# A change to a kernel

A Trainium2 kernel in raw Bass. Each change is traced through the code before it is run; then its result is given, and at the end why.

## The inputs

From the reference program:

~~~python
D_MODEL = 1024
BATCH = 1
SEQ = 256
DEPTH = 1
CHUNK = 64
N_HEADS = 8
HEAD_DIM = 64
ATTN_WIDTH = N_HEADS * HEAD_DIM
N_IDX_HEADS = 4
IDX_DIM = 64
TOPK_MAX = 256
Q_BLOCK = 128
POOL_WINDOWS = (2, 4, 8, 16)
N_POOL_GROUPS = 4
POOL_WIDTH = 512
POOL_GROUP = POOL_WIDTH // N_POOL_GROUPS
N_BRANCHES = 2
PEER_HEADS = 8
PEER_QDIM = 128
PEER_HALF = PEER_QDIM // 2
N_KEYS = 128
N_EXPERTS = N_KEYS * N_KEYS
PEER_TOPK = 16
TOKEN_BLOCK = 128
EPS = 1e-6
IN_SIZES = (ATTN_WIDTH, HEAD_DIM, HEAD_DIM, N_IDX_HEADS * IDX_DIM, IDX_DIM, N_IDX_HEADS, POOL_WIDTH, N_BRANCHES * D_MODEL)
IN_WIDTH = sum(IN_SIZES)
D_RNN = 1344
RNN_BLOCKS = 16
RNN_BLOCK_W = D_RNN // RNN_BLOCKS
RNN_CONV_W = 4
LRU_C = 8.0
N_HEADS_2 = 16
N_KV = 4
GROUP = N_HEADS_2 // N_KV
CMP_LEN = 32
CMP_STRIDE = 16
CMP_HIDDEN = 128
SEL_LEN = 64
N_SELECT = 16
WINDOW = 512
Q_BLOCK_2 = 64
D_FF = 3 * D_MODEL
FFN_CONV_W = 3
NEG = -1e30
FORCE = 1e6
_drawn_inputs = setup_inputs
def setup_inputs(seed=0):
    out = dict(first_inputs(seed))
    for name, value in second_inputs(seed + 1).items():
        if name != "x":
            out[name + "_2"] = value
    return out
def setup_inputs(seed=0):
    import zlib
    import numpy as np
    out = dict(_drawn_inputs(seed))
    spreads = {}
    factors = {'g_norm1': 2.867,
     'g_q': 8.0,
     'g_k': 8.0,
     'g_ik': 4.374,
     'norm1_g_2': 6.183,
     'rg_b_a_2': 25.105,
     'rg_b_x_2': 8.0,
     'q_norm_g_2': 8.0,
     'k_cmp_norm_g_2': 46.894,
     'k_slc_norm_g_2': 8.0,
     'k_win_norm_g_2': 8.0,
     'cmp_pe_k_2': 8.0,
     'cmp_pe_v_2': 22.74,
     'norm2_g_2': 13.347,
     'ffn_conv_b_2': 13.43,
     'rnn_conv_b_2': 3.92}
    for name, (base, spread) in spreads.items():
        noise = np.random.default_rng([zlib.crc32(name.encode()), seed]).standard_normal(out[name].shape)
        drawn = base * np.exp(spread * noise) if base else spread * noise
        out[name] = jnp.asarray(drawn.astype(out[name].dtype))
    for name, factor in factors.items():
        out[name] = (out[name] * factor).astype(out[name].dtype)
    return out
~~~

## The kernel

This version passes the check below. Parts that the changes do not touch are left out, as marked.

~~~python
from contextlib import ExitStack
import numpy as np
import concourse.bass as bass
from concourse import mybir
from concourse.alu_op_type import AluOpType as ALU
ACT = mybir.ActivationFunctionType
F32 = mybir.dt.float32
F32R = mybir.dt.float32r
U32 = mybir.dt.uint32
AX_X = mybir.AxisListType.X
P = 128
S = 256
T = S // P
D = 1024
KC = D // P
NB = 512
BLK = KC * NB
QUARTERS = 4
QUARTER = BLK // QUARTERS
RING = 4
EPS = 1e-6
HD = 64
MASKED = -1e30
BARRED = -1e38
TAKEN = -3e38
# ... lines 26 to 33 left out
NSEL = 64
ADA_B = 6 * D // NB
ADA_DVE = 10
PH, NK, TOPK = 8, 128, 16
SLOTS = PH * TOPK
I2_PER = 4
U_BLOCKS = NK // I2_PER
RB, RW = 16, 84
R_BLOCKS = 2 * RB // QUARTERS
GATES = 48
# ... lines 44 to 47 left out
NCMP, CSTEP, CLEN = 15, 16, 32
FF = 3072
FT = FF // P
F_B = FF // NB
_COLS = [("cT", 8), ("g1", 8), ("g2", 8), ("bada", 48), ("gain1", 8), ("spool", 4), ("n1", 8), ("n2", 8),
         ("gainq", 1), ("gainks", 1), ("gainkw", 1), ("gainkc", 1), ("pek", 16), ("pev", 16),
         ("ffw", 3 * 2 * FT), ("ffb", 2 * FT), ("ba", RB), ("bx", RB), ("lam", RB), ("cw", 4 * RB), ("cb", RB)]
COL = {}
# ... lines 56 to 59 left out
NCOL = _at
def plan():
    order = [f"ada{j}" for j in range(4)]
    for i in range(Z1B):
        order += [f"in{i}"] + [f"ada{j}" for j in [i + 3] if 4 <= j < ADA_DVE]
    order += [f"ada{j}" for j in range(ADA_DVE, ADA_B)]
    order += ["up_attn", "up_pool", "out0", "out1", "pq0", "pq1"]
    order += [f"u{m}" for m in range(U_BLOCKS)] + [f"v{m}" for m in range(U_BLOCKS)]
    order += [f"r{i}" for i in range(R_BLOCKS)] + ["z0", "z1", "rgate"] + [f"z{i}" for i in range(2, Z2B)]
    order += ["cmp"] + [f"ro{i}" for i in range(4)] + ["ao0", "ao1", "oo0", "oo1"]
    for f in range(F_B):
        order += [f"fg{f}", f"fv{f}"]
    return order + [f"dn{i}" for i in range(6)]
ORDER = plan()
AT = {n: i for i, n in enumerate(ORDER)}
N_QUARTERS = QUARTERS * len(ORDER)
PAIRED = {f"in{i}": f"ada{i + 3}" for i in range(Z1B) if 4 <= i + 3 < ADA_DVE}
def quarter_no(name, q):
    if name in PAIRED:
        return QUARTERS * AT[name] + 2 * q
    if name in PAIRED.values():
        return QUARTERS * (AT[name] - 1) + 2 * q + 1
    return QUARTERS * AT[name] + q
NAME_AT = {quarter_no(n, q): n for n in ORDER for q in range(QUARTERS)}
SPLIT = [NAME_AT[b].rstrip("0123456789") in ("in", "pq", "u", "v", "r", "z", "ro", "fg", "fv",
                                                "dn") for b in range(N_QUARTERS)]
def nth_split(b):
    return sum(SPLIT[i] for i in range(b % RING, b + 1, RING))
def build_program(nc, a, out):
    ctx = ExitStack()
    with ctx:
        names = {}
        def sem(name):
            if name not in names:
                names[name] = ctx.enter_context(nc.semaphore(name))
            return names[name]
        def sb(name, shape, dt=F32):
            return ctx.enter_context(nc.sbuf_tensor(name, shape, dt))
        class Pair(tuple):
            def __getitem__(self, key):
                return Pair(x[key] for x in self)
            def rearrange_all(self, inner):
                return Pair(x.rearrange("p (c n) -> p c n", n=inner) for x in self)
        region = sb("region", [P, NK * S])
        ring = sb("ring", [P, RING, QUARTER])
        high = sb("high", [P, RING, QUARTER], F32R)
        low = sb("low", [P, RING, QUARTER], F32R)
        X = sb("X", [P, T, D])
        hTh = sb("hTh", [P, KC, S], F32R)
        hTl = sb("hTl", [P, KC, S], F32R)
        ident = sb("ident", [P, P])
        iota = sb("iota", [P, P])
        ones = sb("ones", [P, P])
        cols = sb("cols", [P, NCOL])
        slotT = sb("slotT", [P, 3, S])
        adaT = sb("adaT", [P, 48])
        tiny = sb("tiny", [P, 64])
        PS = ctx.enter_context(nc.psum_tensor("PS", [P, 8, NB], F32))
        def col(name, i=0, n=P):
            o = COL[name][0] + i
            return cols[0:n, o:o + 1]
        def carve(start):
            at = [start]
            def take(*shape):
                n = int(np.prod(shape))
                v = region[:, at[0]:at[0] + n]
                at[0] += n
                assert at[0] <= NK * S, at[0]
                if len(shape) == 2:
                    v = v.rearrange("p (a b) -> p a b", a=shape[0])
                if len(shape) == 3:
                    v = v.rearrange("p (a b c) -> p a b c", a=shape[0], b=shape[1])
                if len(shape) == 4:
                    v = v.rearrange("p (a b c d) -> p a b c d", a=shape[0], b=shape[1], c=shape[2])
                return v
            return take
# ... lines 136 to 139 left out
        Z = take(T, Z1B * NB)
# ... lines 141 to 144 left out
        SK = take(PH, NK)
# ... lines 146 to 163 left out
        U_EARLY = 80
        take = carve(U_EARLY * S)
        SX = take(T, 2 * PH, NK)
        EQ = SX.rearrange("p t k n -> p (t k n)")[:, 0:PH * TOPK * TOPK].rearrange(
            "p (h k c) -> p h k c", h=PH, k=TOPK)
        TV = take(T, 2 * PH, TOPK)
        TI = take(T, 2 * PH, TOPK)
        CAND = take(PH, TOPK * TOPK)
        BV = take(T, PH, TOPK)
        BI = take(T, PH, TOPK)
        AB = take(2, PH, TOPK)
        BE = take(T, PH, TOPK)
        gsum = take(2, T * PH)
        SLOT = take(3, T, SLOTS)
        QTP = M1.rearrange("p t d -> p (t d)").rearrange("p (c s) -> p c s", c=KC)
# ... lines 179 to 182 left out
        NSG = take(T, 48)
        XN2 = take(T, D)
        RX = take(RB, S)
        RGT = take(RB, S)
        XC = take(RB, S)
        RT = take(RB, S)
        IT = take(RB, S)
# ... lines 190 to 200 left out
        HID = take(2, P)
        kcmp = take(3, P)
        vcmp = take(HD)
        LC = take(T, S)
        cst = take(4, 32)
        PEB = take(2)
# ... lines 207 to 209 left out
        f2 = take(2, NB)
        PZ = N2
        PZT = CT2
# ... lines 213 to 215 left out
        GV = take(FT, S)
        CG = take(4, S)
        CV = take(4, S)
        XN4 = XN2
        staged = Pair((hTh[:, 0:4, :], hTl[:, 0:4, :]))
# ... lines 221 to 228 left out
        def wait_loaded(eng, name, q):
            b = quarter_no(name, q)
            eng.wait_ge(loaded[b % RING], 16 * (b // RING + 1))
        def wait_split(eng, b, r=0):
            eng.wait_ge(left[b % RING], b // RING + 1 + r)
        def wait_used(eng, name, q=QUARTERS - 1):
            b = quarter_no(name, q)
            if SPLIT[b]:
                eng.wait_ge(multiplied[b % RING], nth_split(b))
            else:
                eng.wait_ge(left[b % RING], b // RING + 1)
        def slot(name, q, inner=NB):
            b = quarter_no(name, q)
            if not SPLIT[b]:
                return ring[:, b % RING, :].rearrange("p (c n) -> p c n", n=inner)
            return parts(b).rearrange_all(inner)
        def parts(b):
            return Pair((high[:, b % RING, :], low[:, b % RING, :]))
        def product(pe, out_, stat, mov, start, stop, **kw):
            if not isinstance(stat, Pair):
                return pe.matmul(out_, stat, mov, start=start, stop=stop, **kw)
            (sh, sl), (mh, ml) = tuple(stat), tuple(mov)
            pe.matmul(out_, sh, mh, start=start, stop=False, **kw)
            pe.matmul(out_, sh, ml, start=False, stop=False, **kw)
            return pe.matmul(out_, sl, mh, start=False, stop=stop, **kw)
        hT = Pair((hTh[:, :, :], hTl[:, :, :]))
        normed1 = Z[:, 0, 0:KC * S].rearrange("p (c s) -> p c s", c=KC)
        normed2 = RX.rearrange("p b s -> p (b s)")[:, 0:KC * S].rearrange("p (c s) -> p c s", c=KC)
        def ada_acc(j):
            return acc[:, j % 2, :] if j < 4 else late_acc[:, j - 4, :]
        def free_slot(name, q, ins):
            b = quarter_no(name, q)
            ins.then_inc((multiplied if SPLIT[b] else left)[b % RING], 1)
        def units1():
            for t in range(T):
                for h in range(H1):
                    lo = HD * (h % 2)
                    yield dict(q=NT1[lo:lo + HD, h // 2, t * P:(t + 1) * P],
                               k=NT1[lo:lo + HD, 4, 0:(t + 1) * P], n=t + 1, mask=bias1[:, t, 0:(t + 1) * P],
                               v=[Z[:, j, V1:V1 + HD] for j in range(t + 1)], gate=None,
                               out=PS[lo:lo + HD, 4 + h // 4, (h // 2 % 2) * S + t * P:(h // 2 % 2) * S + (t + 1) * P],
                               start=True)
        def units2():
            for br, (ko, vo) in enumerate(((0, VS2), (4, VW2))):
                for t in range(T):
                    for h in range(H2):
                        lo, g, hp = HD * (h % 2), h // (H2 // KV), h // 2
                        yield dict(q=QT2[lo:lo + HD, hp, t * P:(t + 1) * P],
                                   k=KT2[lo:lo + HD, ko + g, 0:(t + 1) * P], n=t + 1,
                                   mask=causal[:, t, 0:(t + 1) * P],
                                   v=[Z2[:, j, vo + g * HD:vo + (g + 1) * HD] for j in range(t + 1)],
                                   gate=NSG[:, t, 3 * h + 1 + br:3 * h + 2 + br],
                                   out=PS[lo:lo + HD, 4 + hp // 2, (hp % 2) * S + t * P:(hp % 2) * S + (t + 1) * P],
                                   start=False)
        ATTN = {"a1": (list(units1()), LB1, PT1, asm1), "a2": (list(units2()), LB2, PT2, asm2)}
        block = ctx.enter_context(nc.Block())
        @block.sync
        def _(sp_):
            small = sem("small_loaded")
            quarters = a["stream"].rearrange("b q p n -> (b q) p n")
            def quarter_ap(b):
                return quarters[b]
            sp_.dma_start(X[:, :, :], a["x"].rearrange("(t p) d -> p t d", p=P)).then_inc(small, 16)
            sp_.dma_start(cols[:, :], a["cols"]).then_inc(small, 16)
            sp_.dma_start(ident[:, :], a["consts"][:, 0:P]).then_inc(small, 16)
            sp_.dma_start(ones[:, :], a["consts"][:, 2 * P:3 * P]).then_inc(small, 16)
            for b in range(RING):
# ... lines 296 to 308 left out
        SMALL_ALL, LATER_ALL = 16 * 4, 16 * 5
        @block.tensor
        def _(pe):
            def transposes(tag, src, ready, n_ready):
                pe.wait_ge(sem(ready), n_ready)
                for c in range(KC):
                    for t in range(T):
                        last = pe.transpose(PS[:, c // 2, (c % 2) * S + t * P:(c % 2) * S + (t + 1) * P],
                                            src[:, t, c * P:(c + 1) * P], ident[:, :])
                    if c % 2:
                        last.then_inc(sem(f"{tag}_turned"), 1)
            def ada(j):
                src = ada_acc(j)
                if j in (4, 5):
                    pe.matmul(PS[:, 1 + j, :], ones[:, :], src, start=True, stop=False)
                    last = pe.matmul(PS[:, 1 + j, :], ones[0:1, :], brow[0:1, (j - 4) * NB:(j - 3) * NB],
                                     start=False, stop=True)
                else:
                    for q in range(4):
                        last = pe.matmul(PS[:, 7, 4 * j + q:4 * j + q + 1], src[:, q * P:(q + 1) * P],
                                         ones[:, 0:1], start=True, stop=True)
                last.then_inc(sem("ada_summed"), 1)
            def token_major(name, src, bank, per=2, rows=P, first=True, last=True, inner=NB, c0=0):
                for h in range(QUARTERS):
                    if SPLIT[quarter_no(name, h)]:
# ... lines 334 to 346 left out
            def feature_major(name, q, width, place):
                wait_split(pe, quarter_no(name, q))
                w = slot(name, q, P)
                for c in range(KC):
                    ins = product(pe, place, w[:, c, 0:width], hT[:, c, :], start=(c == 0), stop=(c == KC - 1))
                return ins
            def attention(tag):
                units, LB, PT, asm = ATTN[tag]
                n = len(units)
                def logits(u):
                    x = units[u]
                    if u >= 2:
                        pe.wait_ge(sem(f"{tag}_max"), u - 1)
                    pe.matmul(PS[:, u % 2, 0:x["n"] * P], x["q"], x["k"], start=True,
                              stop=True).then_inc(sem(f"{tag}_logits"), 1)
                def turn(u):
                    x = units[u]
                    pe.wait_ge(sem(f"{tag}_norm"), u + 1)
                    if u >= 2:
                        pe.wait_ge(sem(f"{tag}_kept"), u - 1)
                    for j in range(x["n"]):
                        last = pe.transpose(PS[:, 2 + u % 2, j * P:(j + 1) * P], LB[:, u % 3, j * P:(j + 1) * P],
                                            ident[:, :])
                    last.then_inc(sem(f"{tag}_turned"), 1)
                def values(u):
                    x = units[u]
                    pe.wait_ge(sem(f"{tag}_kept"), u + 1)
                    for j in range(x["n"]):
                        last = pe.matmul(x["out"], x["v"][j], PT[:, u % 3, j, :], start=x["start"] and j == 0,
                                         stop=x["start"] and j == x["n"] - 1, skip_group_check=not x["start"])
                    last.then_inc(sem(f"{tag}_values"), 1)
# ... lines 378 to 444 left out
            for t in range(T):
                for h in range(PH):
                    for p in range(2):
                        last = pe.matmul(PS[:, 4 * t + 2 * (h // 4) + p, (h % 4) * NK:(h % 4 + 1) * NK],
                                         QTP[HD * p:HD * (p + 1), h, t * P:(t + 1) * P],
                                         SK[HD * p:HD * (p + 1), h, :], start=True, stop=True)
                    if h % 4 == 3:
                        last.then_inc(sem("peer_scored"), 1)
            def peer_u(m, r=0):
                b = QUARTERS * AT["u0"] + m
                wait_split(pe, b, 2 * r)
                if m % 2 == 0:
                    pe.wait_ge(sem("u_banks_free"), m // 2 + 1 + 4 * r)
                w = parts(b)
                for c in range(KC):
                    last = product(pe, PS[:, m % 8 // 2, (m % 2) * S:(m % 2 + 1) * S], w[:, c * NK:(c + 1) * NK],
                                   hT[:, c, :], start=(c == 0), stop=(c == KC - 1))
                last.then_inc(multiplied[b % RING], 1)
# ... lines 463 to 466 left out
            for w in range(3):
                for t in range(T):
                    last = pe.transpose(PS[:, 6 + w // 2, (w % 2) * S + t * P:(w % 2) * S + (t + 1) * P],
                                        SLOT[:, w, t, :], ident[:, :])
            last.then_inc(sem("slots_turned"), 1)
            with pe.Fori(U_EARLY // 8, NK // 8) as r:
                for k in range(8):
                    peer_u(k, r)
            def gates(g, r=0):
                pe.wait_ge(sem("first_rows_ready"), g + 1 + 2 * r)
                pe.wait_ge(sem("second_rows_ready"), g + 1 + 2 * r)
                pe.wait_ge(sem("gate_banks_free"), g + 1 + 2 * r)
                for j in range(4):
                    last = pe.matmul(PS[:, g % 2, j * P:(j + 1) * P], onehot[:, 0, g % 2, j, :],
                                     onehot[:, 1, g % 2, j, :], start=True, stop=True)
                last.then_inc(sem("gates_placed"), 1)
            pe.sem_inc(sem("gates_placed"), 1)
            with pe.Fori(0, S // 8) as r:
                for g in range(2):
                    gates(g, r)
            def peer_v(m, r=0, first=False):
                b = QUARTERS * AT["v0"] + m
                wait_split(pe, b, r)
                pe.wait_ge(sem("weights_split"), m + 1 + 4 * r)
                w = parts(b)
                for c in range(KC):
                    last = product(pe, PS[:, 4 + c // 2, (c % 2) * S:(c % 2 + 1) * S], w[:, c * P:(c + 1) * P],
                                   staged[:, m % 4, :], start=first and c % 2 == 0, stop=False,
                                   skip_group_check=True)
                last.then_inc(multiplied[b % RING], 1)
            for k in range(4):
                peer_v(k, first=(k == 0))
            with pe.Fori(0, NK // 4 - 1) as r:
                for k in range(4, 8):
                    peer_v(k, r)
            pe.wait_ge(sem("peer_out_kept"), KC)
            for t in range(T):
                for half in range(2):
                    for c in range(4):
                        last = pe.transpose(PS[:, 2 * t + half, c * P:(c + 1) * P],
                                            normed2[:, 4 * half + c, t * P:(t + 1) * P], ident[:, :])
                    last.then_inc(sem("peer_out_turned"), 1)
            transposes("n3", XN2, "n3_scaled", T)
            pe.wait_ge(sem("n3_split"), 2)
            for i in range(2 * RB):
                name, q = f"r{i // QUARTERS}", i % QUARTERS
                if i >= 4:
                    pe.wait_ge(sem("r_kept"), i - 3)
                ins = feature_major(name, q, RW, PS[0:RW, i % 4, 0:S])
                k = i - (2 * RB - 2)
                if k >= 0:
                    w = slot(name, q, P)
                    for t in range(T):
                        for c in range(KC):
                            ins = product(pe, PS[:, 4, t * HD + k * GATES // 2:t * HD + (k + 1) * GATES // 2],
                                          hT[:, c, t * P:(t + 1) * P], w[:, c, RW:RW + GATES // 2],
                                          start=(c == 0), stop=(c == KC - 1))
                free_slot(name, q, ins)
            def z2(i):
                if i < 2:
                    pe.wait_ge(sem("r_kept"), 2 * RB + T)
                else:
                    pe.wait_ge(sem("z2_kept"), 2 * (i - 1))
                token_major(f"z{i}", hT, lambda t, o: 4 + (2 * i + t) % 4)
# ... lines 531 to 536 left out
            for n in range(RB):
# ... lines 538 to 540 left out
                for k in range(2):
                    last = pe.matmul(PS[0:RW, n % 4, k * S:(k + 1) * S], w[2 * k + n // 8][:, n % 8, :],
                                     XC[0:RW, n, :], start=True, stop=True)
                    if k == 0 and n in (RB // 2 - 1, RB // 2, RB - 1):
                        free_slot("rgate", {RB // 2 - 1: 0, RB // 2: 2, RB - 1: 1}[n], last)
                if n < RB - 1:
# ... lines 547 to 577 left out
            pe.matmul(PS[0:HD, 0, 128:128 + HD], HID[:, 0, 0:HD], w2k, start=True, stop=True)
            pe.matmul(PS[:, 1, 128:128 + HD], HID[:, 1, :], w2v, start=True, stop=True).then_inc(sem("cmp_made"), 1)
            pe.wait_ge(sem("kcmp_normed"), 1)
            pe.transpose(PS[:, 2, 0:HD], kcmp[0:HD, 1, :], ident[0:HD, 0:HD]).then_inc(sem("kcmp_turned"), 1)
            pe.wait_ge(sem("kcmp_kept"), 1)
            for t in range(T):
# ... lines 584 to 622 left out
        def _(act):
            steps = [0]
            def link(ins):
                steps[0] += 1
                ins.then_inc(sem("act_step"), 1)
                act.wait_ge(sem("act_step"), steps[0])
            rounding = [0]
            def round_quarter(b, r=0):
                act.wait_ge(loaded[b % RING], 16 * (b // RING + 1) + 16 * r)
                if nth_split(b) > 1:
                    act.wait_ge(multiplied[b % RING], nth_split(b) - 1 + r)
                act.activation(high[:, b % RING, :], ring[:, b % RING, :],
                               ACT.Copy).then_inc(rounded[b % RING], 1)
            def ahead(name, q=QUARTERS - 1, n=RING - 1):
                while rounding[0] <= min(quarter_no(name, q) + n, N_QUARTERS - 1):
                    if SPLIT[rounding[0]]:
                        round_quarter(rounding[0])
                    rounding[0] += 1
            def wait_product(name, q=QUARTERS - 1):
                ahead(name, q)
                wait_used(act, name, q)
            def sumsq(tag, XN, ready=None, n=0):
                if ready:
                    act.wait_ge(sem(ready), n)
                for t in range(T):
                    act.activation(XN[:, t, :], X[:, t, :], ACT.Square,
                                   accum_out=tiny[:, t:t + 1]).then_inc(sem(f"{tag}_sumsq"), 1)
                act.wait_ge(sem(f"{tag}_meansq"), 1)
                act.activation(tiny[:, 4:4 + T], tiny[:, 2:2 + T], ACT.Sqrt).then_inc(sem(f"{tag}_root"), 1)
            def keep_turned(tag, dst, scale=None, shift=None):
                for c in range(KC // 2):
                    act.wait_ge(sem(f"{tag}_turned"), c // 2 + 1)
                    kw = {}
                    if scale:
                        kw["scale"] = scale(c)
                    if shift:
                        kw["bias"] = shift(c)
                    act.activation(dst[:, c, :], PS[:, c // 2, (c % 2) * S:(c % 2 + 1) * S],
                                   ACT.Identity if kw else ACT.Copy, **kw).then_inc(sem(f"{tag}_kept"), 1)
            def attention(tag, scale):
                units, LB, PT, asm = ATTN[tag]
                n = len(units)
                def kept(u):
                    x = units[u]
                    act.wait_ge(sem(f"{tag}_turned"), u + 1)
                    if u >= 3:
                        act.wait_ge(sem(f"{tag}_values"), u - 2)
                    act.activation(PT[:, u % 3, 0:x["n"], :].rearrange("p j q -> p (j q)"),
                                   PS[:, 2 + u % 2, 0:x["n"] * P], ACT.Copy).then_inc(sem(f"{tag}_kept"), 1)
                for u in range(n + 2):
                    if u < n:
# ... lines 674 to 690 left out
            for i in range(Z1B):
                wait_product(f"in{i}")
                for t in range(T):
                    act.activation(Z[:, t, i * NB:(i + 1) * NB], PS[:, (2 * i + t) % 4, :],
                                   ACT.Copy).then_inc(sem("z_kept"), 1)
            act.wait_ge(sem("qk1_meansq"), 1)
            act.activation(st1[:, 1, :], st1[:, 0, :], ACT.Sqrt).then_inc(sem("qk1_root"), 1)
            act.wait_ge(sem("pool_meaned"), 1)
            act.activation(mixT.rearrange("p g s -> p (g s)"), PS[:, 2:4, :].rearrange("p b n -> p (b n)"),
                           ACT.Copy).then_inc(sem("pool_means_kept"), 1)
            act.wait_ge(sem("pool_mixed"), 1)
            for g in range(4):
                act.activation(poolT[:, g, :], PS[:, 4 + g // 2, (g % 2) * S:(g % 2 + 1) * S], ACT.Copy,
                               scale=col("spool", g)).then_inc(sem("pool_kept"), 1)
            keep_turned("qk1", NT1, lambda c: col("gain1", c))
            act.wait_ge(sem("z_kept"), 2 * Z1B)
# ... lines 707 to 711 left out
            for c in range(4):
                act.activation(OT1[:, c, :], PS[:, 4 + c // 2, (c % 2) * S:(c % 2 + 1) * S],
                               ACT.Copy).then_inc(sem("attn1_kept"), 1)
            for i in range(2):
                act.wait_ge(sem("ada_summed"), 5 + i)
                act.activation(gate1[:, i * NB:(i + 1) * NB], PS[:, 5 + i, :],
                               ACT.Copy).then_inc(sem("gate1_kept"), 1)
            keep_turned("m1", MT1)
            ahead("out1")
            sumsq("n2", XN1, "x1_ready", 4)
            keep_turned("n2", normed1, lambda c: adaT[:, 32 + c:33 + c], lambda c: adaT[:, 24 + c:25 + c])
            for i in range(2):
                for j in range(2):
                    wait_product(f"pq{i}", 2 * j + 1)
                    act.activation(QTP[:, 4 * i + 2 * j:4 * i + 2 * j + 2, :].rearrange("p c s -> p (c s)"),
                                   PS[:, 2 * i + j, :], ACT.Copy).then_inc(sem("peer_q_kept"), 1)
            for i in range(8):
                t, q, p = i // 4, i // 2 % 2, i % 2
                act.wait_ge(sem("peer_scored"), i // 2 + 1)
                act.activation(SX[:, t, :, :].rearrange("p (h w) n -> p w h n", w=2)[:, p, 4 * q:4 * q + 4, :],
                               PS[:, i, :].rearrange("p (h n) -> p h n", h=4),
                               ACT.Copy).then_inc(sem("scores_kept"), 1)
            act.wait_ge(sem("scores_kept"), 8)
            act.sem_inc(sem("u_banks_free"), 4)
            def gelu_u(m, r=0):
                b = QUARTERS * AT["u0"] + m
                round_quarter(b + 3, 2 * r)
                round_quarter(b + 4, 2 * r)
                act.wait_ge(multiplied[(b + 1) % RING], nth_split(b + 1) + 2 * r)
                act.activation(region[:, bass.ds(m * S + r * (8 * S), 2 * S)], PS[:, m % 8 // 2, :],
                               ACT.Gelu).then_inc(sem("u_banks_free"), 1)
# ... lines 743 to 752 left out
                for k in range(0, 8, 2):
                    gelu_u(k, r)
            def first_rows(g, r=0):
                if not (isinstance(r, int) and g < 2):
                    act.wait_ge(sem("gates_placed"), g + 2 * r)
                for j in range(4):
                    act.activation(onehot[:, 0, g % 2, j, :], iota[:, :], ACT.Square,
                                   bias=slotT[:, 0, bass.ds(4 * g + j + 8 * r, 1)]).then_inc(sem("rows_squared"), 1)
                act.wait_ge(sem("rows_squared"), 4 * (g + 1) + 8 * r)
                rows = onehot[:, 0, g % 2, :, :].rearrange("p j k -> p (j k)")
                act.activation(rows, rows, ACT.Relu, scale=-1.0,
                               bias=ones[:, 0:1]).then_inc(sem("first_rows_ready"), 1)
            act.wait_ge(sem("x_moved"), 16)
            first_rows(0)
            with act.Fori(0, S // 8 - 1) as r:
                first_rows(1, r)
                first_rows(2, r)
            first_rows(S // 4 - 1)
            with act.Fori(0, NK // 4 - 1) as r:
                for k in range(3, 7):
                    round_quarter(QUARTERS * AT["v0"] + k, r)
            round_quarter(QUARTERS * AT["v0"] + NK - 1)
            rounding[0] = QUARTERS * AT["v0"] + NK
            act.wait_ge(sem("gate_banks_free"), 2 + S // 4)
            act.dma_start(X[:, :, :], out.rearrange("(t p) d -> p t d", p=P)).then_inc(sem("x_moved"), 16)
            wait_used(act, f"v{U_BLOCKS - 1}")
            act.dma_start(C2, a["consts2"]).then_inc(sem("consts2_loaded"), 16)
            for c in range(KC // 2):
                act.activation(normed2[:, c, :], PS[:, 4 + c // 2, (c % 2) * S:(c % 2 + 1) * S], ACT.Copy,
                               scale=adaT[:, 40 + c:41 + c]).then_inc(sem("peer_out_kept"), 1)
            sumsq("n3", XN2, "x2_ready", 4)
            keep_turned("n3", normed2, lambda c: col("n1", c))
            act.wait_ge(sem("lam_abs"), 1)
            act.activation(sp[0:RW, 1, :], sp[0:RW, 0, :], ACT.Exp, scale=-1.0).then_inc(sem("lam_exp"), 1)
            for i in range(2 * RB):
                wait_product(f"r{i // QUARTERS}", i % QUARTERS)
                act.activation(RX[0:RW, i, :] if i < RB else RGT[0:RW, i - RB, :], PS[0:RW, i % 4, 0:S],
                               ACT.Copy if i < RB else ACT.Gelu_apprx_tanh).then_inc(sem("r_kept"), 1)
            for t in range(T):
                act.activation(NSG[:, t, :], PS[:, 4, t * HD:t * HD + GATES], ACT.Sigmoid).then_inc(sem("r_kept"), 1)
            def z2(i):
                wait_product(f"z{i}")
                for t in range(T):
                    act.activation(Z2[:, t, i * NB:(i + 1) * NB], PS[:, 4 + (2 * i + t) % 4, :],
                                   ACT.Copy).then_inc(sem("z2_kept"), 1)
            z2(0)
            z2(1)
            act.wait_ge(sem("decay_ready"), 1)
# ... lines 801 to 809 left out
            for n in range(RB):
                act.wait_ge(sem("rgate_kept"), 2 * n + 2)
                act.activation(RT[0:RW, n, :], RT[0:RW, n, :], ACT.Tanh,
                               scale=sp[0:RW, 7, n:n + 1]).then_inc(sem("tanh_done"), 1)
            act.wait_ge(sem("tanh_done"), RB)
            act.wait_ge(sem("xc_used"), 1)
# ... lines 816 to 829 left out
            for c in range(KC // 2):
                act.wait_ge(sem("c2_turned"), c // 2 + 1)
                src = PS[:, c // 2, (c % 2) * S:(c % 2 + 1) * S]
                act.activation(CT2[0:HD, c, :], src[0:HD, :], ACT.Copy).then_inc(sem("c2_kept"), 1)
                act.activation(CT2[HD:P, c, 0:S - 1], src[HD:P, 1:S], ACT.Copy).then_inc(sem("c2_kept"), 1)
            for t in range(T):
                act.activation(Z2[:, t, MR2:MR2 + 2 * D], Z2[:, t, MR2:MR2 + 2 * D],
# ... lines 837 to 855 left out
            for c in range(KC):
                act.activation(OT2[:, c, :], PS[:, 4 + c // 2, (c % 2) * S:(c % 2 + 1) * S],
                               ACT.Copy).then_inc(sem("attn2_kept"), 1)
            keep_turned("m2", MT2)
            sumsq("n4", XN4, "x3_ready", 4)
# ... lines 861 to 869 left out
        def _(dve):
            steps = [0]
            def link(ins):
                steps[0] += 1
                ins.then_inc(sem("dve_step"), 1)
                dve.wait_ge(sem("dve_step"), steps[0])
            def scaled(tag, XN):
                dve.wait_ge(sem(f"{tag}_sumsq"), T)
                dve.tensor_scalar(tiny[:, 2:2 + T], tiny[:, 0:T], 1.0 / D, EPS, ALU.mult,
                                  ALU.add).then_inc(sem(f"{tag}_meansq"), 1)
                dve.wait_ge(sem(f"{tag}_root"), 1)
                link(dve.reciprocal(tiny[:, 6:6 + T], tiny[:, 4:4 + T]))
                for t in range(T):
                    dve.tensor_scalar(XN[:, t, :], X[:, t, :], tiny[:, 6 + t:7 + t], None,
                                      ALU.mult).then_inc(sem(f"{tag}_scaled"), 1)
            def split_input(tag, src):
                for i, c in enumerate((slice(0, KC // 2), slice(KC // 2, KC))):
                    dve.wait_ge(sem(f"{tag}_kept"), KC)
                    link(dve.tensor_copy(hTh[:, c, :], src[:, c, :]))
                    dve.tensor_tensor(hTl[:, c, :], src[:, c, :], hTh[:, c, :].bitcast(F32),
                                      ALU.subtract).then_inc(sem(f"{tag}_split"), 1)
            def split_fours(name, src, i, before, rows=P):
                wait_used(dve, f"{name}{i - 2}" if i >= 2 else before)
                half, c = slice(4 * (i % 2), 4 * (i % 2) + 4), slice(4 * i, 4 * i + 4)
                link(dve.tensor_copy(hTh[0:rows, half, :], src[0:rows, c, :]))
                dve.tensor_tensor(hTl[0:rows, half, :], src[0:rows, c, :], hTh[0:rows, half, :].bitcast(F32),
                                  ALU.subtract).then_inc(sem("fours_split"), 1)
            def keep_turned(tag, dst, scale=None, shift=None):
                for c in range(KC // 2, KC):
                    dve.wait_ge(sem(f"{tag}_turned"), c // 2 + 1)
                    src = PS[:, c // 2, (c % 2) * S:(c % 2 + 1) * S]
                    if scale and shift:
                        ins = dve.tensor_scalar(dst[:, c, :], src, scale(c), shift(c), ALU.mult, ALU.add)
                    elif scale:
                        ins = dve.tensor_scalar(dst[:, c, :], src, scale(c), None, ALU.mult)
                    else:
                        ins = dve.tensor_copy(dst[:, c, :], src)
                    ins.then_inc(sem(f"{tag}_kept"), 1)
            def attention(tag, scale):
                units, LB, PT, asm = ATTN[tag]
                n = len(units)
# ... lines 911 to 933 left out
            def bc(ap, axis, n):
                v = ap.unsqueeze(axis)
                shape = list(v.shape)
                shape[axis] = n
                return v.broadcast_to(shape)
# ... lines 939 to 1083 left out
            for w in range(3):
                dve.tensor_scalar(slotT[:, w, :], PS[:, 6 + w // 2, (w % 2) * S:(w % 2 + 1) * S],
                                  -1.0 if w == 0 else 1.0, None, ALU.mult).then_inc(sem("slots_saved"), 1)
            dve.wait_ge(sem("slots_saved"), 3)
            dve.sem_inc(sem("gate_banks_free"), 2)
            def rows(g, r=0):
                if not (isinstance(r, int) and g < 2):
                    dve.wait_ge(sem("gates_placed"), g + 2 * r)
                for j in range(4):
                    n = bass.ds(4 * g + j + 8 * r, 1)
                    last = dve.tensor_scalar(onehot[:, 1, g % 2, j, :], iota[:, :], slotT[:, 1, n], slotT[:, 2, n],
                                             ALU.is_equal, ALU.mult)
                last.then_inc(sem("second_rows_ready"), 1)
            act_v = region[:, :].rearrange("p (i n) -> p i n", n=S)
            def weigh(g, r=0):
                dve.wait_ge(sem("gates_placed"), g + 2 + 2 * r)
                v = act_v[:, :, bass.ds(4 * g + 8 * r, 4)]
                dve.tensor_tensor(v, v, PS[:, g % 2, :].rearrange("p (n i) -> p i n", n=4),
                                  ALU.mult).then_inc(sem("gate_banks_free"), 1)
# ... lines 1103 to 1111 left out
            weigh(S // 4 - 2)
            weigh(S // 4 - 1)
            dve.wait_ge(sem("gate_banks_free"), 2 + S // 4)
            def split_weights(m, r=0):
                b = QUARTERS * AT["v0"] + m
                if m >= 4:
                    dve.wait_ge(multiplied[b % RING], nth_split(b) - 1 + r)
                src = region[:, bass.ds(m * S + r * (4 * S), S)]
                hi, lo = tuple(staged[:, m % 4, :])
                dve.tensor_copy(hi, src).then_inc(sem("weights_rounded"), 1)
                dve.wait_ge(sem("weights_rounded"), m + 1 + 4 * r)
                dve.tensor_tensor(lo, src, hi.bitcast(F32), ALU.subtract).then_inc(sem("weights_split"), 1)
            for m in range(4):
                split_weights(m)
            with dve.Fori(0, NK // 4 - 1) as r:
                for k in range(4, 8):
                    split_weights(k, r)
            wait_used(dve, f"v{U_BLOCKS - 1}")
            for c in range(KC // 2, KC):
                dve.tensor_scalar(normed2[:, c, :], PS[:, 4 + c // 2, (c % 2) * S:(c % 2 + 1) * S], adaT[:, 40 + c:41 + c],
                                  None, ALU.mult).then_inc(sem("peer_out_kept"), 1)
            dve.wait_ge(sem("x_moved"), 32)
            for t in range(T):
                for half in range(2):
                    dve.wait_ge(sem("peer_out_turned"), 2 * t + half + 1)
                    xs = X[:, t, half * NB:(half + 1) * NB]
                    dve.tensor_tensor(xs, xs, PS[:, 2 * t + half, :], ALU.add).then_inc(sem("x2_ready"), 1)
            dve.wait_ge(sem("x2_ready"), 4)
            scaled("n3", XN2)
            lam = cols[0:RW, COL["lam"][0]:COL["lam"][0] + RB]
            s = [sp[0:RW, i, :] for i in range(8)]
            link(dve.tensor_scalar(s[2], lam, -1.0, None, ALU.mult))
            dve.tensor_tensor(s[0], lam, s[2], ALU.max).then_inc(sem("lam_abs"), 1)
            dve.wait_ge(sem("lam_exp"), 1)
            link(dve.tensor_scalar(s[3], s[1], 2.0, None, ALU.add))
            link(dve.reciprocal(s[4], s[3]))
            link(dve.tensor_tensor(s[5], s[1], s[4], ALU.mult))
            link(dve.tensor_tensor(s[6], s[5], s[5], ALU.mult))
            link(dve.tensor_scalar(s[7], s[6], 1.0 / 15, 1.0 / 13, ALU.mult, ALU.add))
            for k in (11, 9, 7, 5, 3, 1):
                link(dve.tensor_tensor(s[7], s[7], s[6], ALU.mult))
                link(dve.tensor_scalar(s[7], s[7], 1.0 / k, None, ALU.add))
            link(dve.tensor_tensor(s[7], s[7], s[5], ALU.mult))
            link(dve.tensor_scalar(s[7], s[7], 8.0, None, ALU.mult))
            link(dve.tensor_scalar(s[2], s[2], 0.0, 4.0, ALU.max, ALU.mult))
            dve.tensor_tensor(s[7], s[7], s[2], ALU.add).then_inc(sem("decay_ready"), 1)
            keep_turned("n3", normed2, lambda c: col("n1", c))
            split_input("n3", normed2)
            for n in range(RB):
                dve.wait_ge(sem("r_kept"), n + 1)
# ... lines 1162 to 1170 left out
            def flat(b):
                return b[0:RW, :, :].rearrange("p b s -> p (b s)")
# ... lines 1173 to 1176 left out
            dve.wait_ge(sem("tanh_done"), RB)
            link(dve.tensor_scalar(flat(RX), flat(RT), 1.0, None, ALU.add))
            link(dve.reciprocal(flat(RX), flat(RX)))
            dve.wait_ge(sem("root_tanh"), 1)
# ... lines 1181 to 1285 left out
            for half in range(2):
                wait_used(dve, f"oo{half}")
                for t in range(T):
                    xs = X[:, t, half * NB:(half + 1) * NB]
                    dve.tensor_tensor(xs, xs, PS[:, 4 + 2 * t + half, :], ALU.add).then_inc(sem("x3_ready"), 1)
            dve.wait_ge(sem("x3_ready"), 4)
            scaled("n4", XN4)
# ... lines 1293 to 1322 left out
            for t in range(T):
                for half in range(2):
                    xs = X[:, t, half * NB:(half + 1) * NB]
                    dve.tensor_tensor(xs, xs, PS[:, 2 * t + half, :], ALU.add).then_inc(sem("result_ready"), 1)
        @block.gpsimd
        def _(pool):
            def lower_quarter(b, r=0):
                pool.wait_ge(rounded[b % RING], nth_split(b) + r)
                pool.tensor_tensor(low[:, b % RING, :], ring[:, b % RING, :], high[:, b % RING, :].bitcast(F32),
                                   ALU.subtract).then_inc(left[b % RING], 1)
# ... lines 1333 to 1363 left out
def lay_out(v):
    f = np.float32
    def kblocks(w, cuts):
        k = w.shape[0] // P
        w3 = w.reshape(k, P, w.shape[1])
        res = []
        for idx in cuts:
            blk = np.zeros((P, k, BLK // k), f)
            blk[:, :, :len(idx)] = w3[:, :, idx].transpose(1, 0, 2)
            res.append(blk.reshape(P, BLK))
        return res
    def column_quarters(w, cuts):
        w3 = w.reshape(KC, P, w.shape[1])
        qs = np.zeros((len(cuts), P, KC, P), f)
        for i, idx in enumerate(cuts):
            qs[i, :, :, :len(idx)] = w3[:, :, idx].transpose(1, 0, 2)
        return list(qs.reshape(len(cuts) // QUARTERS, QUARTERS, P, QUARTER))
    def ranges(n, w=NB):
        return [np.arange(i, min(i + w, n)) for i in range(0, n, w)]
    def rows4(w):
        k = w.shape[0] // P
        return [w.reshape(k, P, D)[4 * i:4 * i + 4].transpose(1, 0, 2).reshape(P, BLK) for i in range(k // 4)]
    blocks = {}
    def put(prefix, lst):
        for i, b in enumerate(lst):
            blocks[f"{prefix}{i}"] = b
# ... lines 1390 to 1430 left out
    def place(name, m):
        o = COL[name][0]
        assert m.shape[1] == COL[name][1], name
        cols[:m.shape[0], o:o + m.shape[1]] = m
    def feat(x):
        return x.reshape(-1, P).T
    twice = lambda x: np.concatenate([x, x])[:, None]
    place("cT", feat(v["c"][0]))
    place("g1", feat(v["g_norm1"][0]))
# ... lines 1440 to 1460 left out
    consts = np.concatenate([np.eye(P), np.tile(np.arange(P), (P, 1)), np.ones((P, P))], axis=1).astype(f)
    s, t = np.arange(S)[:, None], np.arange(S)[None, :]
    band = np.stack([((s <= t) & (s > t - w)) / np.minimum(t + 1, w) - (s == t) for w in (2, 4, 8, 16)])
    band = band.reshape(4, T, P, S).transpose(2, 1, 0, 3).reshape(P, -1).astype(f)
    q = np.arange(S)
    causal = np.where(np.arange(S)[None] <= q[:, None], 0.0, MASKED).reshape(T, P, S).transpose(1, 0, 2).reshape(P, -1)
    i = np.arange(16)
    ok = (i[None] < NCMP) & (i[None] * CSTEP + CLEN - 1 <= q[:, None])
    ok = ok.reshape(T, P, 16).transpose(1, 0, 2).reshape(P, -1)
    consts2 = np.concatenate([causal.astype(f), np.where(ok, 0.0, MASKED).astype(f), ok.astype(f),
                              v["cmp_w2_k_2"], v["cmp_w2_v_2"]], axis=1)
    return {
        "x": v["x"][0], "stream": stream, "cols": cols, "consts": consts, "consts2": consts2, "band": band,
        "brow": v["b_ada"][0][None, 2 * D:3 * D], "wpool": v["w_pool_grp"][0].transpose(1, 0, 2).reshape(P, -1),
        "skeys": v["peer_subkeys"][0].transpose(1, 3, 0, 2).reshape(P, -1),
    }
def kernel(**inputs):
    import concourse.bacc as _bacc
    from concourse.bass_utils import run_bass_kernel_spmd as _run
    nc = _bacc.Bacc("TRN2", target_bir_lowering=False, num_devices=1)
    arrays = {n: np.ascontiguousarray(x) for n, x in lay_out({k: np.asarray(x) for k, x in inputs.items()}).items()}
    aps = {n: nc.dram_tensor(f"in_{n}", x.shape, mybir.dt.from_np(x.dtype), kind="ExternalInput").ap()
           for n, x in arrays.items()}
    out = nc.dram_tensor("result", (S, D), F32, kind="ExternalOutput").ap()
    build_program(nc, aps, out)
    r = _run(nc, [{f"in_{n}": x for n, x in arrays.items()}], core_ids=[0])
    return r.results[0]["result"].reshape(1, S, D)
~~~

## The check

Each version is built for the chip and then run in the instruction-level simulator with its race detector on. The run must end, and the outputs must be finite and agree with the reference within bounds. A version can fail by a data race, a semaphore race, a deadlock, NaN or inf, wrong values, a read of memory that it has not written, or a refusal by the build. The simulator fills memory that was never written with NaN and refuses most reads of bytes that still belong to an earlier tile.

## Change 1, to the kernel above

~~~diff
--- before.py
+++ after.py
@@ -114,6 +114,7 @@
         slotT = sb("slotT", [P, 3, S])
         adaT = sb("adaT", [P, 48])
         tiny = sb("tiny", [P, 64])
+        gate2 = sb("gate2", [P, D])
         PS = ctx.enter_context(nc.psum_tensor("PS", [P, 8, NB], F32))
         def col(name, i=0, n=P):
             o = COL[name][0] + i
@@ -489,23 +490,21 @@
                 wait_split(pe, b, r)
                 pe.wait_ge(sem("weights_split"), m + 1 + 4 * r)
                 w = parts(b)
-                for c in range(KC):
-                    last = product(pe, PS[:, 4 + c // 2, (c % 2) * S:(c % 2 + 1) * S], w[:, c * P:(c + 1) * P],
-                                   staged[:, m % 4, :], start=first and c % 2 == 0, stop=False,
-                                   skip_group_check=True)
+                for t in range(T):
+                    for half in range(2):
+                        last = product(pe, PS[:, 4 + 2 * t + half, :], staged[:, m % 4, t * P:(t + 1) * P],
+                                       w[:, half * NB:(half + 1) * NB], start=first, stop=False,
+                                       skip_group_check=True)
                 last.then_inc(multiplied[b % RING], 1)
+            for c in range(KC):
+                last = pe.matmul(PS[:, 2 + c // 4, (c % 4) * P:(c % 4 + 1) * P],
+                                 adaT[:, 40 + c:41 + c].broadcast_to([P, P]), ident[:, :], start=True, stop=True)
+            last.then_inc(sem("gate2_spread"), 1)
             for k in range(4):
                 peer_v(k, first=(k == 0))
             with pe.Fori(0, NK // 4 - 1) as r:
                 for k in range(4, 8):
                     peer_v(k, r)
-            pe.wait_ge(sem("peer_out_kept"), KC)
-            for t in range(T):
-                for half in range(2):
-                    for c in range(4):
-                        last = pe.transpose(PS[:, 2 * t + half, c * P:(c + 1) * P],
-                                            normed2[:, 4 * half + c, t * P:(t + 1) * P], ident[:, :])
-                    last.then_inc(sem("peer_out_turned"), 1)
             transposes("n3", XN2, "n3_scaled", T)
             pe.wait_ge(sem("n3_split"), 2)
             for i in range(2 * RB):
@@ -768,6 +767,9 @@
                 first_rows(1, r)
                 first_rows(2, r)
             first_rows(S // 4 - 1)
+            act.wait_ge(sem("gate2_spread"), 1)
+            for i in range(2):
+                act.activation(gate2[:, i * NB:(i + 1) * NB], PS[:, 2 + i, :], ACT.Copy).then_inc(sem("gate2_kept"), 1)
             with act.Fori(0, NK // 4 - 1) as r:
                 for k in range(3, 7):
                     round_quarter(QUARTERS * AT["v0"] + k, r)
@@ -777,9 +779,6 @@
             act.dma_start(X[:, :, :], out.rearrange("(t p) d -> p t d", p=P)).then_inc(sem("x_moved"), 16)
             wait_used(act, f"v{U_BLOCKS - 1}")
             act.dma_start(C2, a["consts2"]).then_inc(sem("consts2_loaded"), 16)
-            for c in range(KC // 2):
-                act.activation(normed2[:, c, :], PS[:, 4 + c // 2, (c % 2) * S:(c % 2 + 1) * S], ACT.Copy,
-                               scale=adaT[:, 40 + c:41 + c]).then_inc(sem("peer_out_kept"), 1)
             sumsq("n3", XN2, "x2_ready", 4)
             keep_turned("n3", normed2, lambda c: col("n1", c))
             act.wait_ge(sem("lam_abs"), 1)
@@ -1127,15 +1126,14 @@
                 for k in range(4, 8):
                     split_weights(k, r)
             wait_used(dve, f"v{U_BLOCKS - 1}")
-            for c in range(KC // 2, KC):
-                dve.tensor_scalar(normed2[:, c, :], PS[:, 4 + c // 2, (c % 2) * S:(c % 2 + 1) * S], adaT[:, 40 + c:41 + c],
-                                  None, ALU.mult).then_inc(sem("peer_out_kept"), 1)
             dve.wait_ge(sem("x_moved"), 32)
+            dve.wait_ge(sem("gate2_kept"), 2)
             for t in range(T):
                 for half in range(2):
-                    dve.wait_ge(sem("peer_out_turned"), 2 * t + half + 1)
-                    xs = X[:, t, half * NB:(half + 1) * NB]
-                    dve.tensor_tensor(xs, xs, PS[:, 2 * t + half, :], ALU.add).then_inc(sem("x2_ready"), 1)
+                    o = half * NB
+                    link(dve.tensor_tensor(f2[:, half, :], PS[:, 4 + 2 * t + half, :], gate2[:, o:o + NB], ALU.mult))
+                    dve.tensor_tensor(X[:, t, o:o + NB], X[:, t, o:o + NB], f2[:, half, :],
+                                      ALU.add).then_inc(sem("x2_ready"), 1)
             dve.wait_ge(sem("x2_ready"), 4)
             scaled("n3", XN2)
             lam = cols[0:RW, COL["lam"][0]:COL["lam"][0] + RB]
@@ -1477,7 +1475,7 @@
 def kernel(**inputs):
     import concourse.bacc as _bacc
     from concourse.bass_utils import run_bass_kernel_spmd as _run
-    nc = _bacc.Bacc("TRN2", target_bir_lowering=False, num_devices=1)
+    nc = _bacc.Bacc("TRN2", target_bir_lowering=False, num_devices=1, dynamic_dma_scratch_size=1024)
     arrays = {n: np.ascontiguousarray(x) for n, x in lay_out({k: np.asarray(x) for k, x in inputs.items()}).items()}
     aps = {n: nc.dram_tensor(f"in_{n}", x.shape, mybir.dt.from_np(x.dtype), kind="ExternalInput").ap()
            for n, x in arrays.items()}
~~~

### Trace

1. Hunks in order.
 - `gate2 = sb("gate2", [P, D])`: a new fp32 SBUF tensor, 4096 bytes per partition.
 - PE: `peer_v` swaps its operands. Stationary is `staged[:, m % 4, t * P:(t + 1) * P]`, moving is `w[:, half * NB:(half + 1) * NB]`, output is bank 4+2t+half. Eight matmuls into banks 2 and 3 are added, with `gate2_spread`. The 16 transposes with `peer_out_turned` go.
 - ACT: wait on `gate2_spread`, then two copies from banks 2 and 3 to `gate2`, incrementing `gate2_kept`. Its four `normed2` evacuations go.
 - DVE: its four evacuations go. It waits on `gate2_kept`, multiplies into `f2`, then adds to `X`.
 - `dynamic_dma_scratch_size=1024` in the constructor.

2. Space. QUARTER is 8*512/4 = 1024. `region` is 131072. `ring`, `high`, `low` are 3*16384 = 49152, total 180224. `X`, `hTh`, `hTl` are 3*8192, total 204800. `ident`, `iota`, `ones` add 1536, total 206336. NCOL: the first line gives 100; four gains 104; pek and pev 136; ffw 280; ffb 328; ba, bx, lam 376; cw 440; cb 456, which is 1824 bytes, total 208160. `slotT` 3072, `adaT` 192, `tiny` 256: 211680. The old limit by the Trainium skill's SBUF page is 224 KiB less 16 KiB of descriptor scratch, about 208 KiB, so the old code fitted with about 1,200 bytes. With `gate2` the total is 215776. That needs the smaller scratch: 229376 - 1024 = 228352. It fits if the argument reserves what its name says. Every printed DMA is issued from SP or ACT, which do not use that scratch; whether the left-out Pool lines issue one is not visible.

3. Product algebra. The old output was w-block.T @ staged, feature by token. The new one is staged.T @ w: out[token, d] = sum over experts of staged[expert, token] * w[expert, d]. `parts(b)` is a pair of [128, 1024], so the moving slice is [128, 512] and the stationary is [128, 128]. The output is 512 fp32, exactly one bank. `product` keeps the three terms sh*mh, sh*ml, sl*mh, symmetric under the swap up to which cross term is which; both remain. Operand dtypes on both sides stay float32r.

4. Start flags. For m=0, `start=first` is true for (t, half) = (0,0), (0,1), (1,0), (1,1), banks 4, 5, 6, 7, once each. Only the first of the three matmuls takes it. m=1, a middle m=60 and m=127 have start False and add onto the whole bank. Could one start erase another's bits? Each bank gets a single start and one group, so no. The old `c % 2 == 0` was needed for two groups per bank; the new shape has one.

5. Reuse of `staged` and of the ring. `last.then_inc(multiplied[b % RING], 1)` still comes once per m, on the fourth product. The DVE waits `multiplied[b % RING]` at nth_split(b)-1+r before rewriting staged[m%4]. m=4 waits for m=0, m=127 for m=123. PE matmuls complete in program order, so the last increment covers all twelve matmuls.

6. The spread. Stationary `adaT[:, 40 + c:41 + c].broadcast_to([P, P])` is K=128 by M=128 with every column equal. Moving is `ident`. out[m, n] = sum over k of adaT[k, 40+c] * I[k, n] = adaT[n, 40+c]. c=0 goes to bank 2 columns 0-127, c=3 to bank 2 columns 384-511, c=7 to bank 3 columns 384-511. So gate2[:, 128c+n] is the gate of feature 128c+n, which is what the old per-partition scale applied. Both operands are fp32 in SBUF, and a zero step along the free dimension fits an access pattern. Each start clears bits only; earlier columns' data stay, and nothing accumulates on them.

7. Who wrote adaT 40..47 before PE reads? The writer is in left-out lines; `ada` is partly left out. PE by then has waited 64 times on `second_rows_ready` from DVE and `first_rows_ready` from ACT. The n2 scaling, with columns 24-39, lies far earlier, and nothing printed writes adaT this late.

8. Are banks 2 and 3 free? Their last users are `peer_u`, with banks m%8//2 = 0..3, and `gelu_u` on ACT. ACT is strict FIFO, and its last gelu stands before `first_rows(0)`. PE's first `gates(0)` needs `first_rows_ready` 1, itself behind a wait on `rows_squared` 4. The last gates call, g=63, waits for 64. So the gelu reads precede the spread. `gates` and `weigh` use banks 0 and 1; the slot transposes use 6 and 7, saved before `gate_banks_free` rises. While ACT copies banks 2 and 3, PE writes only banks 4-7 and DVE reads 0 and 1.

9. Can ACT's new wait lock? ACT has issued `first_rows(63)` when it waits. PE needs first_rows_ready 64, second_rows_ready 64, gate_banks_free 64; DVE supplies the latter two without needing any v quarter that ACT rounds after this wait. The spread follows gates(63) and precedes `peer_v(0)`, so ACT proceeds to round v quarters. No cycle. `gate2_kept` reaches 2 before the v loop; DVE's wait is met.

10. Removed waits. PE previously waited on `peer_out_kept` before writing banks 0-3. Now its next writes there are `transposes("n3", ...)`, behind `n3_scaled` 2. DVE scales only after `gate2_kept` 2, all `weigh` calls and `x2_ready` 4. So ACT's reads of 2 and 3, and DVE's reads of 0, 1 and 4-7, precede. Bank 4 is next written in the r phase, behind `n3_split`. `normed2` no longer holds the peer result; `keep_turned("n3")` writes it before `split_input` reads it.

11. DVE tail. `wait_used(dve, "v31")` covers the last product. The multiply has one PSUM input and one SBUF input, which is legal, with fp32 output to SBUF. `link` waits on the result before the add reads f2. At t=1, half=0, f2[:, 0] is overwritten: its reader, the add of t=0 half=0, is older on an in-order queue with a linked op between. X is awaited by `x_moved` 32. The `link` counter stays consistent, being straight-line code.

12. Where does f2 live? `f2 = take(2, NB)` is in `region`. The weights there are dead: DVE itself read them in `split_weights`, and the last v product is done. ACT writes XN2 only after `x2_ready` 4. One neighbour is concurrent: ACT's `dma_start(C2, a["consts2"])`, issued after the same v31 wait, with nothing ordering it against f2. Do C2 and f2 overlap? Both carve origins are in left-out lines. C2 holds masks kept until the second attention, and f2 is declared after `PEB`, as a scratch of the same second half. No printed line shows an overlap, and none proves disjointness. Left-out Pool work in this window is likewise unseen.

13. Weighing. The algebra, bank use, start flags and waits close. The riskiest new access is the write of `f2` beside the C2 load, whose placement is hidden; next comes the spread into banks 2 and 3, closed by `pe.wait_ge(sem("first_rows_ready"), g + 1 + 2 * r)`. If anything fails, a race on f2 would come first. The forecast is a pass.

Verdict before the run: it passes the check (chance of passing: 79 in 100).

### Result

The version passed the check. It also gave the right result on a Trainium2 chip.

## Why change 1 passed

A near version failed with a data race:

~~~text
PsumBankConflict: PSUM bank conflict (core 0): PE WRITE(PS) and the earlier DVE READ(PS) both use PSUM bank 0, partitions 0-31, and nothing orders them: the earlier instruction is DVE instruction #876 and engine PE is only synchronized with DVE instructions through #875.
Prior Instruction I-8738 : DVE TensorTensor wait:S[gates_placed]>=64 out=[dt.float32@region_set+248:[[32768, 128], [256, 128], [1, 4]]] in=[dt.float32@region_set+248:[[32768, 128], [256, 128], [1, 4]], dt.float32@PS_set:[[4096, 128], [1, 128], [128, 4]]] op=AluOpType.mult  update:S[gate_banks_free]++1
[cut]
~~~

From that version to this one:

~~~diff
--- before.py
+++ after.py
@@ -498,5 +498,5 @@
                 last.then_inc(multiplied[b % RING], 1)
             for c in range(KC):
-                last = pe.matmul(PS[:, c // 4, (c % 4) * P:(c % 4 + 1) * P],
+                last = pe.matmul(PS[:, 2 + c // 4, (c % 4) * P:(c % 4 + 1) * P],
                                  adaT[:, 40 + c:41 + c].broadcast_to([P, P]), ident[:, :], start=True, stop=True)
             last.then_inc(sem("gate2_spread"), 1)
@@ -770,5 +770,5 @@
             act.wait_ge(sem("gate2_spread"), 1)
             for i in range(2):
-                act.activation(gate2[:, i * NB:(i + 1) * NB], PS[:, i, :], ACT.Copy).then_inc(sem("gate2_kept"), 1)
+                act.activation(gate2[:, i * NB:(i + 1) * NB], PS[:, 2 + i, :], ACT.Copy).then_inc(sem("gate2_kept"), 1)
             with act.Fori(0, NK // 4 - 1) as r:
                 for k in range(3, 7):
~~~

The place most exposed is where PE's gate spread is written: it follows `gates(63)` on PE while DVE may still be weighing. The last gates call waits for `gate_banks_free` 64, which is 2 plus weighs 0 to 61. `weigh(62)` waits for `gates_placed` 64 and reads bank 62 % 2 = 0; `weigh(63)` reads bank 1. PE waits for neither before the spread.

The near version wrote the spread to `PS[:, c // 4, ...]`, banks 0 and 1. Its message fits: DVE TensorTensor #876, `wait:S[gates_placed]>=64`, reads bank 0, and PE is synchronized only through #875. That identifies `weigh(62)` against the spread.

`PS[:, 2 + c // 4, ...]` moves the write to banks 2 and 3, and the ACT copies follow with `PS[:, 2 + i, :]`. The last readers there are the `gelu_u` activations on ACT, issued before every `first_rows`. PE waits for `first_rows_ready` up to 64 before the spread, and the Trainium skill calls the ScalarE queue strict FIFO. During the ACT copies PE writes banks 4 to 7.

The deciding rule is in the message and in the Trainium skill's PSUM page: two engines may not use one bank and quadrant unordered. The passing version also ran correctly on a chip; the near version on a chip is not run.

The trace in hindsight. Step 8 decided it: it put `gates` and `weigh` on banks 0 and 1, and closed banks 2 and 3 by the gelu order and `first_rows_ready` 64. It did not say that the final two weighs are unordered with the spread, which is what makes the bank choice necessary.



Steps 2, 7 and 12 rested partly on left-out lines. The pass settles their doubts for this build: the space fits with the smaller scratch, `adaT` 40 to 47 is written in time, and the `f2` writes do not race with the C2 load. Step 13 ranked that `f2` doubt first; the near run shows the spread's banks were the tighter place.

To carry over. When PE work is added after a loop that alternates PSUM banks, count which of the other engine's final reads PE's last wait covers; put the new output in banks whose last readers are behind a wait that PE has already passed.
